# A change to a kernel

A Trainium2 kernel in raw Bass. Each change is traced through the code before it is run; then its result is given, and at the end why.

## The inputs

From the reference program:

~~~python
D_MODEL = 1024
BATCH = 1
SEQ = 256
DEPTH = 4
N_MIXERS = 3
EPS = 1e-6
SB_HEAD_DIM = 64
SB_HEADS = D_MODEL // SB_HEAD_DIM
Q_BLOCK = 128
CHUNK = 128
SG_WIDTH = D_MODEL
SG_GROUPS = 8
SG_HEAD_DIM = SG_WIDTH // SG_GROUPS
SSM_GROUP = 16
SSM_GROUPS = D_MODEL // SSM_GROUP
SSM_STATE = 64
DT_MIN = 1e-3
DT_MAX = 1e-1
D_FF = 2816
CONV_K = 3
N_A = (DEPTH + 2) // 3
N_B = (DEPTH + 1) // 3
N_C = DEPTH // 3
DEPTH_2 = 1
HEAD_DIM = 64
ROPE_DIM = HEAD_DIM // 4
ROPE_THETA = 500000.0
NORM_EPS = 1e-6
ATTN_SCALE = HEAD_DIM ** -0.5
NSA_HEADS = 8
NSA_GROUPS = 2
NSA_REP = NSA_HEADS // NSA_GROUPS
CMP_LEN = 32
CMP_STRIDE = 16
CMP_HIDDEN = 256
SEL_BLOCK = 64
SEL_TOPN = 8
WINDOW = 512
WIN_QBLOCK = 128
NSA_QCHUNK = 64
MOBA_HEADS = 8
MOBA_BLOCK = 256
MOBA_TOPK = 3
MOBA_QCHUNK = 16
PAD_MULT = 256
D_FF_2 = ((-(-8 * D_MODEL // 3)) + 255) // 256 * 256
PLE_DIM = 256
IN_COLS = sum(IN_SPLITS)
IN_CUTS = tuple(int(c) for c in np.cumsum(IN_SPLITS)[:-1])
def setup_inputs(seed=0):
    out = dict(first_inputs(seed))
    for name, value in second_inputs(seed + 1).items():
        if name != "x":
            out[name + "_2"] = value
    return out
def setup_inputs(seed=0):
    import zlib
    import numpy as np
    out = dict(_drawn_inputs(seed))
    spreads = {}
    factors = {'sg_norm_g': 2.926,
     'ssm_lam_re': 8.0,
     'ssm_log_dt': 2.749,
     'ssm_b_re': 3.601,
     'ssm_b_im': 3.583,
     'ssm_c_re': 3.63,
     'ssm_c_im': 3.501,
     'ffn_conv_b': 4.392,
     'nsa_q_gain_2': 6.33,
     'nsa_kc_gain_2': 8.0,
     'nsa_ks_gain_2': 8.0,
     'nsa_kw_gain_2': 8.0,
     'nsa_pe_k_2': 8.0,
     'nsa_pe_v_2': 3.957,
     'moba_q_gain_2': 6.347,
     'moba_k_gain_2': 7.138,
     'g_ple_2': 3.645}
    for name, (base, spread) in spreads.items():
        noise = np.random.default_rng([zlib.crc32(name.encode()), seed]).standard_normal(out[name].shape)
        drawn = base * np.exp(spread * noise) if base else spread * noise
        out[name] = __import__('jax').numpy.asarray(drawn.astype(out[name].dtype))
    for name, factor in factors.items():
        out[name] = (out[name] * factor).astype(out[name].dtype)
    return out
~~~

## The kernel

This version passes the check below. Parts that the changes do not touch are left out, as marked.

~~~python
from contextlib import ExitStack
import numpy as np
import concourse.bass as bass
from concourse import mybir
ALU = mybir.AluOpType
ACT_F = mybir.ActivationFunctionType
AX = mybir.AxisListType
F32 = mybir.dt.float32
F32R = mybir.dt.float32r
I32 = mybir.dt.int32
P = 128
T = 256
# ... lines 13 to 19 left out
NHL = 3
MAGIC = 12582912.0
SCALE = 64 ** -0.5
SEMAPHORE = {name: of for of, names in {
    "s5_prep_dve": ("s5_int", "s5_scale", "s5_par", "s5_kd", "s5_rden"),
    "s5_prep_pool": ("s5_exponent", "s5_angle", "s5_den", "s5_rows", "s5_param", "s5_iota", "s5_table", "s5_mult", "s5_bmul", "s5_bp",
                     "s5_emul", "s5_e0", "s5_e", "s5_d", "s5_zero"),
    "trig_act": ("s5_sin", "s5_abs", "s5_cos", "nsa_sin", "nsa_abs", "nsa_cos"),
    "nsa_prep_dve": ("nsa_turn", "nsa_pos", "nsa_angle", "pos_zero", "nsa_rot"),
    "const_pool": ("const", "nsa_const", "fg2", "ws_masked"),
# ... lines 30 to 36 stand in the diff
    "cmp_pe": ("dup_out", "ht_turned", "c_kv", "c_tab", "c_scores", "c_turned", "c_out"),
    "cmp_dve": ("kt2", "fl_in", "fl_cut", "hid", "kc_raw", "vc", "c_step", "kc_mean", "rope_kc", "kc", "bd", "sc_top", "c_prob", "cmp_out"),
    "cmp_act": ("fh_cut", "ht", "kc_sq", "sc_exp", "c_pc"),
    "heads_dve": ("head_out", "head_ss", "turn_mean", "vv_n", "qt_dve", "mix_out"),
    "heads_act": ("kcv", "head_sq", "qt_act", "vv_m", "mix_sig"),
    "merge_dve": ("gate_mul", "gate_sum"),
    "soft_dve": ("a_max", "a_nmax", "a_recip", "a_scale"),
    "stick_dve": ("zm", "zl", "m_sum"),
    "stick_act": ("z_exp", "ln1p", "w_exp"),
    "resid_dve": ("x_half", "x_new"),
# ... lines 47 to 59 left out
    def up(self, name, *key, by=1):
        of = SEMAPHORE.get(name, name)
        n = self.count.get(of, 0) + by
        self.count[of] = n
        assert self.value.get((name, key), n if self.final else None) == (n if self.final else None), (name, key)
        self.value[name, key] = n
        return self.handle.get(of), by
    def on(self, name, *key):
        return SEMAPHORE.get(name, name), self.value[name, key] if self.final else 0
# ... lines 69 to 71 left out
    def then_inc(self, sem, by):
        return self
# ... lines 74 to 77 left out
    def wait_ge(self, name, value):
        if self.e is not None and self.seen.get(name, 0) < value:
            self.seen[name] = value
            self.e.wait_ge(self.sig.handle[name], value)
# ... lines 82 to 113 left out
def carve(ar, off, *dims):
    n = int(np.prod(dims))
    v = ar[:, off:off + n]
    if len(dims) == 2:
        v = v.rearrange("p (a b) -> p a b", b=dims[1])
    elif len(dims) == 3:
        v = v.rearrange("p (a b c) -> p a b c", b=dims[1], c=dims[2])
    elif len(dims) == 4:
        v = v.rearrange("p (a b c d) -> p a b c d", b=dims[1], c=dims[2], d=dims[3])
    return v
def rows(w, r0, n, c0, c1):
    return w[r0:r0 + n * P, c0:c1].rearrange("(k p) n -> p k n", p=P)
def weight_plan(A):
# ... lines 127 to 141 left out
        up, dn = (A["ffn_w_up"][l], A["ffn_w_down"][l]) if l < 4 else (A["w_ffn_in_2"][0], A["w_ffn_out_2"][0])
# ... lines 143 to 145 left out
                    tile(("up", l, s, blk), rows(up, 0, 8, s * DFF + blk * 256, s * DFF + (blk + 1) * 256), 8, 256)
# ... lines 147 to 162 left out
    def second():
        win = A["w_in_2"][0]
        tile(("kc",), rows(win, 0, 8, 512, 768), 8, 256)
        for name, c0 in (("qm", 1304), ("km", 1816), ("vm", 2328), ("qn", 0), ("kvn", 768)):
# ... lines 167 to 186 left out
class Net:
    def __init__(self, nc, A, out, stack):
        self.nc, self.A, self.out = nc, A, out
        self.sig = Signals()
        self.up, self.on = self.sig.up, self.sig.on
# ... lines 192 to 201 left out
        self.ar = sb("arena", [P, 10240])
        self.ar2 = sb("arena2", [P, 9216])
# ... lines 204 to 218 left out
        self.jk = carve(self.ar, 8192, 2, D)
        self.cst = carve(self.ar2, 8192, 7, P)
        self.wsS = carve(self.ar2, 7168, 8, P)
        self.wsT = carve(self.ar2, 6144, 8, P)
# ... lines 223 to 242 left out
    def cut_hi(self, ac, key, ahead=NHL - 1):
# ... lines 244 to 334 left out
    def add_residual(self, dv, st, nxt, key):
# ... lines 336 to 350 left out
        self.rstd(dv, nxt, 1)
    def rstd(self, dv, st, t):
# ... lines 353 to 368 left out
        po.affine_select(out=self.ident[:, :], in_=self.ident[:, :], compare_op=ALU.not_equal, fill=1.0, base=0,
                         pattern=[[-1, P]], channel_multiplier=1).then_inc(*self.up("const", "ident"))
        po.memset(self.nones[:, :], -1.0).then_inc(*self.up("const", "nones"))
        po.wait_ge(*self.on("const", "nones"))
        po.affine_select(out=self.ntri[:, :], in_=self.nones[:, :], compare_op=ALU.is_ge, fill=0.0, base=0,
                         pattern=[[-1, P]], channel_multiplier=1).then_inc(*self.up("const", "ntri"))
        po.memset(self.hpi[:, :], float(np.pi / 2)).then_inc(*self.up("const", "hpi"))
        po.memset(self.mhalf[:, :], -0.5).then_inc(*self.up("const", "mhalf"))
    def setup_sp(self, sp):
# ... lines 378 to 382 left out
        pst = self.ar[:, 0:P]
        sp.dma_start(pst[0:64, :], self.A["norm_g"].rearrange("a b (k p) -> (a b k) p", p=P)).then_inc(*self.up("gains_in", by=16))
    def gains_pe(self, pe):
        pe.wait_ge(*self.on("gains_in"))
        pe.wait_ge(*self.on("const", "ident"))
        pe.transpose(self.B[0][:, 0:64], self.ar[0:64, 0:P], self.ident[0:64, 0:64]).then_inc(*self.up("gains_turned"))
# ... lines 389 to 403 left out
    def diag(self, st):
        return carve(self.ar, 2048, 2, P) if st == "second" else carve(self.ar, 8192, 2, P)
    def wait_x(self, e, st, t, j, half=False):
        if st == "stick0":
            e.wait_ge(*self.on(f"x_in{t}{j}"))
        elif half:
# ... lines 410 to 412 left out
    def norm_act(self, ac, st, gcol, more=None):
# ... lines 414 to 452 left out
    def diag_dve(self, dv, st, t):
        rs, dg = self.small("rs" + st, 6), self.diag(st)
        dv.wait_ge(*self.on("rstd", st, t))
# ... lines 456 to 458 left out
    def rstd_pool(self, po, st):
        rs = self.small("rs" + st, 6)
        for t in range(2):
# ... lines 462 to 464 left out
            po.tensor_tensor(rs[:, t:t + 1], rs[:, 2 + t:3 + t], self.mhalf[:, 0:1], ALU.pow).then_inc(*self.up("rstd", st, t))
# ... lines 466 to 491 left out
    def conv_buf(self, blk):
        return carve(self.ar, (blk % 2) * 1024, 4, 256)
    def gate_buf(self, blk):
        return carve(self.ar, 2048 + (blk % 2) * 512, 2, 256)
    def prod_buf(self, blk):
        return carve(self.ar, 3072 + (blk % 2) * 512, 2, 256)
# ... lines 498 to 504 left out
                    w = self.tile(pe, "up", l, s, blk)
# ... lines 506 to 522 left out
    def ffn_act(self, ac, l, hook=None):
# ... lines 524 to 597 left out
    def stick_bufs(self):
        m, w, ln = ([self.ar[:, o + 384 * i:o + 384 * i + 384] for i in range(n)] for o, n in ((6144, 4), (7680, 4), (9216, 2)))
        return carve(self.ar, 0, 8, 256), carve(self.ar, 2048, 8, 256), carve(self.ar, 4096, 2, D), (m, ln, w)
# ... lines 601 to 606 left out
    def stick_pe(self, pe, st, early=None):
# ... lines 608 to 649 left out
        def values(p):
# ... lines 651 to 657 left out
            elif 1 <= p < 5:
# ... lines 659 to 691 left out
    def stick_act(self, ac, st, early=None):
# ... lines 693 to 702 left out
        def fill(what, *key):
            if what == "proj":
                self.cut_hi(ac, ("proj", st, key[0]))
            elif what == "qk":
# ... lines 707 to 786 left out
    def stick_pool(self, po, st, early=None):
# ... lines 788 to 862 left out
    def gating_bufs(self):
        return (carve(self.ar, 0, 8, 256), carve(self.ar, 2048, 2, D), carve(self.ar, 4096, 8, P), carve(self.ar, 5120, 2, D),
                [self.ar[:, 7168 + i * 256:7424 + i * 256] for i in range(3)])
# ... lines 866 to 931 left out
    def gating_pool(self, po):
        ss, rs = self.small("ssg", 2), self.small("rsg", 2)
        po.wait_ge(*self.on("vg_mean"))
        po.tensor_tensor(rs, ss, self.mhalf[:, 0:2], ALU.pow).then_inc(*self.up("vg_rstd"))
    def gating_dve(self, dv, nxt):
# ... lines 937 to 961 left out
        for s in range(4):
            self.cut_lo(dv, ("gu", s))
            if s == 0:
                dv.wait_ge(*self.on("vg_rstd"))
# ... lines 966 to 974 left out
    def s5_views(self):
        v = [carve(self.ar2, 4608 + 32 * i, 32) for i in range(12)]
# ... lines 977 to 984 left out
        k["row"] = [self.ar2[0:32, 4096 + P * i:4096 + P * i + P] for i in range(4)]
        return k
    def s5_prep_bufs(self):
        a, a2 = self.ar, self.ar2
        return {"br": carve(a2, 5120, 32, 16), "bi": carve(a2, 5632, 32, 16), "Bp": a2[:, 0:4096].rearrange("p (q c i h) -> p q c i h", q=32, c=2, i=4),
                "bm": [carve(a2, 7168 + 512 * i, 32, 16) for i in range(4)], "T": carve(a, 4096, 32, 2, 64),
                "tm": [carve(a2, 2048 * i, 32, 64) for i in range(2)],
                "c": [carve(a, 4096 + 1024 * i, 8, 2, 64) for i in range(2)], "E0": [carve(a, 6144 + 1024 * i, 32, 32) for i in range(2)],
                "e0": [carve(a, 8192 + 512 * i, 32, 16) for i in range(2)], "em": [carve(t, 0, 32, 16) for t in (self.em, self.p2)],
                "TT": a[:, 4096:6144].rearrange("p (j q i n) -> p j q i n", j=4, q=4, i=4), "KP": carve(a2, 8192, 8, 4, 32), "DE": carve(a2, 8192, 8, 32),
                "KT": a[:, 9216:10240].rearrange("p (j d n) -> p j d n", j=8, d=4),
                "BM": [a[:, 6144 + 1024 * i:7168 + 1024 * i] for i in range(2)]}
    def s5_in(self):
        return self.ar2[:, 0:4096].rearrange("p (j q c s) -> p j q c s", j=8, q=4, c=2)
    def s5_out(self):
        return self.ar2[:, 4096:8192].rearrange("p (c q d h) -> p c q d h", c=2, q=32, d=4)
# ... lines 1001 to 1003 left out
    def s5_params_pool(self, po):
# ... lines 1005 to 1059 left out
        sq, p2 = carve(self.ar2, 4992, 2, 32), k["p2"]
# ... lines 1061 to 1079 left out
        po.dma_start(self.s5w.rearrange("j p n -> p j n")[:, :, 0:512],
                     self.ar[:, 4096:8192].rearrange("p (j n) -> p j n", j=8)).then_inc(*self.up("s5w_tab", by=16))
# ... lines 1082 to 1105 left out
    def s5_powers_pool(self, po):
# ... lines 1107 to 1119 left out
        po.memset(self.ar[:, 4096:6144], 0.0).then_inc(*self.up("s5_zero"))
# ... lines 1121 to 1177 left out
    def s5_prep_act(self, ac, l):
# ... lines 1179 to 1187 left out
        def at1(blk):
            if blk + 1 in self.S5_B:
# ... lines 1190 to 1193 left out
                for hf in range(2):
                    j = 2 * (blk - self.S5_K - 1) + hf
                    ac.wait_ge(*(self.on("s5_turned", 1, blk, hf) if blk in self.S5_B else self.on("s5_turned", 1, self.S5_K, 0)))
                    for g in range(2):
                        ins = ac.activation(b["BM"][hf].rearrange("p (a g h) -> p a g h", a=32, g=2)[:, :, g, :],
                                            self.ar2[:, 512 * j:512 * j + 512].rearrange("p (a h) -> p a h", h=16), ACT_F.Copy, scale=par6[:, g:g + 1])
# ... lines 1200 to 1217 left out
    def s5_prep_dve(self, dv, l):
# ... lines 1219 to 1226 left out
        def at0(blk):
            if blk == 1:
                dv.wait_ge(*self.on("s5_turned", 0, 1, 0))
                dv.tensor_copy(self.ar2[:, 4608:4704], self.B[0][:, 0:96]).then_inc(*self.up("prep_out", 0, 1))
# ... lines 1231 to 1251 left out
        def at1(blk):
# ... lines 1253 to 1255 left out
            if blk in self.S5_B:
                for hf in range(2):
                    j = 2 * (blk - self.S5_B[0]) + hf
                    dv.wait_ge(*self.on("s5_turned", 1, blk, hf))
                    ins = dv.tensor_copy(self.ar2[:, 512 * j:512 * j + 512], banks[hf][:, :])
# ... lines 1261 to 1280 left out
            if blk == self.S5_KP:
                dv.wait_ge(*self.on("s5_turned", 1, blk, 0))
                for hf in range(2):
                    ins = dv.tensor_copy(b["KP"][:, 4 * hf:4 * hf + 4, :, :].rearrange("p j q n -> p (j q n)"), banks[hf][:, :])
                ins.then_inc(*self.up("prep_out", 1, blk))
        return at0 if l == 0 else at1
    def s5_bufs(self):
        a = self.ar
        r = {"t": [carve(a, 6144 + 512 * i, 4, 2, 64) for i in range(2)], "z": [carve(a, 7168 + 512 * i, 4, 2, 64) for i in range(2)],
             "cz": [carve(a, 8192 + 512 * i, 4, 2, 64) for i in range(2)], "sz": [carve(a, 9216 + 512 * i, 4, 2, 64) for i in range(2)],
# ... lines 1291 to 1301 stand in the diff
    def glu_bank(self, hf, c, t):
        return self.B[4 - 4 * hf + 2 * t + c]
    def s5_pe(self, pe):
        U4, _, R = self.s5_bufs()
        B = self.B
        def u_slot(s):
            w = self.tile(pe, "su", s)
            if s >= 2:
                pe.wait_ge(*self.on("u_act", s - 2))
                pe.wait_ge(*self.on("u_dve", s - 2))
            if s == 0:
                ins = self.feat_major_pair(pe, w, B[4], "s5")
            else:
                for m in range(2):
# ... lines 1316 to 1322 stand in the diff
            for qq in range(4):
                for c in range(2):
                    for g in range(2):
                        o = B[j % 2][64 * g:64 * g + 64, (2 * qq + c) * 64:(2 * qq + c + 1) * 64]
                        ins = pe.matmul(o, self.s5_in()[:, j, qq, c, :], R["um"][j % 2][:, g, qq, :], start=True, stop=True)
            ins.then_inc(*self.up("drive", j))
        def read_out(j):
            toep, xc = self.s5_toep(j), self.s5_xc(j)
            cz, sz = R["cz"][j % 2], R["sz"][j % 2]
            def y(qq, i):
# ... lines 1333 to 1341 left out
            pe.wait_ge(*self.on("cz", j))
            pe.wait_ge(*self.on("sz_im", j))
            for c in range(2):
                for src in (cz, sz):
# ... lines 1346 to 1369 left out
        drive(0)
        drive(1)
        u_slot(2)
        drive(2)
        u_slot(3)
        drive(3)
        for j in range(8):
            read_out(j)
            if j < 4:
                drive(j + 4)
            if j in (4, 6):
                glu(0, (j - 4) // 2, 0)
        glu(1, 0, 0)
        glu(1, 1, 0)
        for hf in range(2):
            glu(hf, 1, 1)
            glu(hf, 0, 1)
# ... lines 1387 to 1394 stand in the diff
    def s5_load_toep(self, ac, j):
        for jj in range(4):
            ac.wait_ge(*self.on(f"s5w_t{jj}", 1))
        if j >= 2:
            ac.wait_ge(*self.on("y", j - 2))
        ac.dma_start(self.s5_toep(j).rearrange("p q i n -> p (q i n)"), self.s5w[j, :, 512:1024]).then_inc(*self.up(f"toep_in{j % 2}", j, by=16))
    def s5_expand(self, ac, j):
        _, par6, _ = self.s5_masks()
        ac.wait_ge(*self.on("s5_e", 3, 1))
        if j >= 2:
            ac.wait_ge(*self.on("y", j - 2))
        for c in range(2):
            for g in range(2):
                ins = ac.activation(self.s5_xc(j)[c][:, :, g, :], self.s5_out()[:, c, 4 * j:4 * j + 4, :, :].rearrange("p q d h -> p (q d) h"),
                                    ACT_F.Copy, scale=par6[:, g:g + 1])
        ins.then_inc(*self.up("s5_xc", j))
# ... lines 1411 to 1417 stand in the diff
    def s5_masked(self, ac, j):
        U4, _, R = self.s5_bufs()
        par, _, _ = self.s5_masks()
        ac.wait_ge(*self.on("u_act", j // 2))
        ac.wait_ge(*self.on("u_dve", j // 2))
# ... lines 1423 to 1429 stand in the diff
        for qq in own:
            for i in range(4):
                src = self.B[4 + s % 2][32 * qq:32 * qq + 32, :].rearrange("p (m c i) -> p m c i", m=2, i=4)[:, :, :, i]
                dst = U4[32 * i:32 * i + 32, 2 * s:2 * s + 2, qq, :]
                ins = e.activation(dst, src, ACT_F.Copy) if own[0] == 0 else e.tensor_copy(dst, src)
        ins.then_inc(*self.up("u_act" if own[0] == 0 else "u_dve", s))
    def s5_act(self, ac):
        _, yT, R = self.s5_bufs()
        B = self.B
        def gelu(n):
# ... lines 1440 to 1445 left out
        for j in range(3):
            self.s5_load_tab(ac, j)
# ... lines 1448 to 1451 left out
        self.cut_hi(ac, ("su", 1))
        self.s5_expand(ac, 0)
        self.s5_unfold(ac, 1, (0, 1))
        self.s5_magnitudes(ac, 0)
        self.s5_magnitudes(ac, 1)
        self.cut_hi(ac, ("su", 2))
        self.s5_expand(ac, 1)
        self.s5_unfold(ac, 2, (0, 1, 2))
        self.s5_load_tab(ac, 3)
        self.cut_hi(ac, ("su", 3))
# ... lines 1462 to 1467 stand in the diff
            if j == 3:
# ... lines 1469 to 1478 stand in the diff
                self.s5_masked(ac, j + 6)
            if j % 2 and j != 3:
                gelu(j // 2)
            if j == 4:
                self.cut_hi(ac, ("glu", 0, 0, 0))
            if j == 6:
                self.cut_hi(ac, ("glu", 0, 1, 0))
        self.cut_hi(ac, ("glu", 1, 0, 0))
        self.cut_hi(ac, ("glu", 1, 1, 0))
        for hf in range(2):
            self.cut_hi(ac, ("glu", hf, 1, 1))
            self.cut_hi(ac, ("glu", hf, 0, 1))
            for t in range(2):
                g = self.ar[:, 4096 + 512 * (2 * hf + t):4608 + 512 * (2 * hf + t)]
                ac.wait_ge(*(self.on("tile", "glu", hf, 1, 1) if t else self.on("glu_first", hf, 1, 1)))
                ac.activation(g, self.glu_bank(hf, 1, t)[:, :], ACT_F.Sigmoid).then_inc(*self.up("glu_gate", hf, t))
    def s5_pool(self, po):
        U4, _, R = self.s5_bufs()
        par, _, _ = self.s5_masks()
        for j in range(4):
            po.wait_ge(*self.on("u_act", j // 2))
            po.wait_ge(*self.on("u_dve", j // 2))
            if j >= 2:
                po.wait_ge(*self.on("drive", j - 2))
            po.tensor_tensor(R["um"][j % 2].rearrange("p g q c -> p g (q c)"),
                             U4[:, j, :, :].rearrange("p q c -> p (q c)").unsqueeze(1).to_broadcast([P, 2, 256]),
                             par.unsqueeze(2).to_broadcast([P, 2, 256]), ALU.mult).then_inc(*self.up("u_masked", j))
        for h in range(8):
            po.wait_ge(*(self.on("z_in", h + 1) if h < 7 else self.on("cz", 7)))
            po.wait_ge(*self.on("scan", h))
            if h >= 2:
                po.wait_ge(*self.on("y", h - 2))
            po.tensor_tensor(R["sz"][h % 2][:, :, 1, :], R["z"][h % 2][:, :, 0, :], self.s5_tab(h)[:, :, 1, :],
                             ALU.mult).then_inc(*self.up("sz_im", h))
    def s5_dve(self, dv, nxt):
        U4, yT, R = self.s5_bufs()
        mag4, B = self.s5_views()["mag4"], self.B
        def turn_in(n):
# ... lines 1517 to 1520 left out
            dv.wait_ge(*self.on("drive", n))
# ... lines 1522 to 1526 left out
        def turned(n):
            z, (t1, t2) = R["z"][n % 2], R["t"]
            dv.wait_ge(*self.on("bu", n))
            if n >= 2:
                dv.wait_ge(*self.on("cz", n - 2))
                dv.wait_ge(*self.on("sz_im", n - 2))
            dv.tensor_tensor(z[:, :, 0, :], t1[:, :, 0, :], t2[:, :, 1, :], ALU.add)
            dv.tensor_tensor(z[:, :, 1, :], t1[:, :, 1, :], t2[:, :, 0, :], ALU.subtract).then_inc(*self.up("z_in", n))
        def scan(n):
# ... lines 1536 to 1538 left out
            dv.tensor_tensor_scan(z, self.s5_mag(n).rearrange("p q c t -> p (q c t)"), z, 0.0, ALU.mult, ALU.add).then_inc(*self.up("scan", n))
        def turn_out(n):
            dv.wait_ge(*self.on("scan", n))
# ... lines 1542 to 1545 left out
            dv.tensor_tensor(R["cz"][n % 2], z, tab[:, :, 0:1, :].to_broadcast([P, 4, 2, 64]), ALU.mult).then_inc(*self.up("cz", n))
# ... lines 1547 to 1557 left out
        scan(0)
# ... lines 1559 to 1561 left out
        for n in range(2, 9):
            if n < 8:
                turn_in(n)
            scan(n - 1)
# ... lines 1566 to 1583 left out
        for hf in range(2):
            self.cut_lo(dv, ("glu", hf, 1, 1))
            self.cut_lo(dv, ("glu", hf, 0, 1), 2 - hf)
            for t in range(2):
                g = self.ar[:, 4096 + 512 * (2 * hf + t):4608 + 512 * (2 * hf + t)]
# ... lines 1589 to 1601 left out
        self.rstd(dv, nxt, 1)
    def nsa_views(self):
        a2 = self.ar2
        v = {"CM": carve(a2, 5632, 3, P), "CM2": carve(a2, 6016, 2, 16), "GG": carve(a2, 6048, 6, 64), "ROT": carve(a2, 6432, 2, 2, 8),
             "ROTC": carve(a2, 6464, 2, 8), "REP": carve(a2, 6480, 8, 16), "BDM": carve(a2, 6608, 8), "DUP": carve(a2, 6624, 2, P),
             "PE_T": carve(a2, 6880, 2, 16), "W2": carve(a2, 6912, 2, 2, 64), "PST": carve(a2, 7168, 2, P), "BD": carve(a2, 7424, 8, 64),
             "KC": carve(a2, 7936, 2, 64), "VC": carve(a2, 8064, 2, 64), "KCT": carve(a2, 5376, 32), "HID": carve(a2, 8208, 2, 2, 30),
             "SCR": carve(a2, 8336, 256), "PS": carve(a2, 8600, 2, 256), "FG": carve(self.ar, 6144, D), "FG2": carve(self.ar, 7168, D)}
# ... lines 1610 to 1629 left out
        po.affine_select(out=diag, in_=diag, compare_op=ALU.is_ge, fill=NEG, base=0, pattern=[[0, 2], [-1, P]], channel_multiplier=1)
        po.affine_select(out=CM2, in_=CM2, compare_op=ALU.is_ge, fill=NEG, base=-31, pattern=[[P, 2], [-16, 16]], channel_multiplier=1)
        po.affine_select(out=REP[0:16, :, :], in_=REP[0:16, :, :], compare_op=ALU.not_equal, fill=1.0, base=0,
                         pattern=[[0, 8], [-1, 16]], channel_multiplier=1)
        po.affine_select(out=BDM, in_=BDM, compare_op=ALU.is_ge, fill=0.0, base=0, pattern=[[-16, 8]],
                         channel_multiplier=1).then_inc(*self.up("nsa_const", "half"))
        po.wait_ge(*self.on("nsa_const", "half"))
        po.memset(CM2[:, :, 15:16], NEG)
        po.affine_select(out=BDM, in_=BDM, compare_op=ALU.is_ge, fill=0.0, base=15, pattern=[[16, 8]], channel_multiplier=-1)
# ... lines 1639 to 1712 left out
    def final_rstd_pool(self, po):
        rs = self.small("rsf", 4)
        po.wait_ge(*self.on("fn", 1))
        po.tensor_tensor(rs[:, 2:4], rs[:, 0:2], self.mhalf[:, 0:2], ALU.pow).then_inc(*self.up("fn_rstd"))
# ... lines 1717 to 1736 left out
    def fn_junk(self, o):
        at = (0, 512, 1024, 1536, 1792, 2048)
        return self.ar[:, at[o]:at[o + 1]]
    def final_norm_dve(self, dv):
# ... lines 1741 to 1746 left out
        dv.wait_ge(*self.on("fn_rstd"))
# ... lines 1748 to 1757 left out
    HEADS = (("qm", 12, 8), ("km", 20, 8), ("qn", 0, 8), ("kvn", 8, 4))
    SQ_USE = {(name, t): 2 * i + t for i, name in enumerate(("qm", "km", "qn", "kvn")) for t in range(2)}
    SQ_KEY = [(name, t) for name in ("qm", "km", "qn", "kvn") for t in range(2)]
    BLOCK_BANKS = {"qm": (2, 3), "km": (0, 1), "vm": (6, 7), "qn": (2, 3), "kvn": (0, 1)}
    QT_OUT = {3: ("qt_dve", 4), 4: ("qt_act", 5), 5: ("qt_dve", 6), 6: ("qt_act", 7), 0: ("qt_dve", 7), 1: ("qt_act", 7), 2: ("qt_dve", 7)}
# ... lines 1763 to 1765 left out
    def mix_views(self):
        a, a2 = self.ar, self.ar2
        v = {"QK": carve(a, 0, 2, 28, 64), "VV": carve(a, 3584, 2, 12, 64), "GT": carve(a, 5120, 2, 24),
             "SQ": [carve(a, 5184 + 512 * i, 8, 64) for i in range(3)], "RSQ": carve(a, 6720, 2, 28), "RSC": carve(a, 6784, 4, 256), "RSN": carve(a2, 4608, 4, 192),
             "QT": carve(a2, 0, 14, 256), "KT2": carve(a2, 3584, 2, 2, 256), "kcv": carve(a, 9216, 2, 256),
             "fh": self.oh[:, :, :].rearrange("p a b -> p (a b)"), "fl": self.ol[:, :, :].rearrange("p a b -> p (a b)"),
             "HT": a2[0:30, 4096:4608], "GTF": a2[0:24, 5376:5632], "OA": carve(a, 5248, 2, 16, 64), "SC": carve(a, 9600, 2, 2, 4 * 16), "PC": carve(a, 9856, 2, P),
             "PB": [a[:, 7296 + 384 * i:7680 + 384 * i] for i in range(3)], "PTB": [a[:, 8448 + 384 * i:8832 + 384 * i] for i in range(3)],
             "GZ": [[carve(a, 2048 * br + 512 * s, 2, 256) if 4 * br + s < 7 else carve(a2, 3584, 2, 256) for s in range(4)] for br in range(2)]}
# ... lines 1775 to 1781 left out
    def second_pe(self, pe):
        N, V, B = self.nsa_views(), self.mix_views(), self.B
        QK, QT, VV = V["QK"], V["QT"], V["VV"]
        def block(name):
            bk = self.BLOCK_BANKS[name]
            for s in range(2):
                w = self.tile(pe, name, s)
                if s == 0:
                    if name == "km":
                        pe.wait_ge(*self.on("kcv"))
                    if name in ("qn", "kvn"):
                        pe.wait_ge(*self.on("head_out", {"qn": "qm", "kvn": "km"}[name], 1))
# ... lines 1794 to 1799 left out
        for c in range(2):
            for g in range(2):
                ins = pe.matmul(B[4 + c][:, g * 256:(g + 1) * 256], N["DUP"][:, g, :], V["kcv"][:, c, :], start=True, stop=True)
# ... lines 1803 to 1805 left out
        block("qn")
        block("kvn")
        pe.wait_ge(*self.on("fl_cut"))
        self.heads_turn_pe(pe, V, 3, ("rope_moba",))
        self.heads_turn_pe(pe, V, 4, ("rope_moba",))
        self.heads_turn_pe(pe, V, 5, ("vv_m", 0))
        self.heads_turn_pe(pe, V, 6, ("vv_m", 1))
        w = self.tile(pe, "mix")
        pe.wait_ge(*self.on("head_out", "qn", 1))
# ... lines 1815 to 1817 left out
        self.attend_pe(pe, N, V)
# ... lines 1819 to 1824 left out
    def heads_turn_pe(self, pe, V, p, done):
        pe.wait_ge(*self.on(*done))
        for k in range(2):
            for t in range(2):
                j = 2 * p + k
                ins = pe.transpose(self.B[self.QT_OUT[p][1]][:, k * 256 + t * P:k * 256 + (t + 1) * P],
                                   V["QK"][:, t, 2 * j:2 * j + 2, :].rearrange("p a b -> p (a b)"), self.ident[:, :])
        ins.then_inc(*self.up("qt_turned", p))
# ... lines 1833 to 1865 left out
    def attend_pe(self, pe, N, V):
# ... lines 1867 to 1901 left out
        def c_turn():
            pe.wait_ge(*self.on("ht"))
            pe.wait_ge(*self.on("qt_dve", 2))
# ... lines 1905 to 1907 left out
        def c_hidden():
            pe.wait_ge(*self.on("hid"))
            pe.wait_ge(*self.on("w2_in1"))
            for c in range(2):
                for g in range(2):
                    for hf in range(2):
                        ins = pe.matmul(side[0:15, (2 * c + g) * 64:(2 * c + g) * 64 + 64], N["HID"][:, c, hf, g * 15:g * 15 + 15],
                                        N["W2"][:, c, hf, :], start=(hf == 0), stop=(hf == 1))
            ins.then_inc(*self.up("c_kv"))
        def c_tables():
            pe.wait_ge(*self.on("kc"))
            pe.transpose(side[:, 0:16], N["KC"][0:16, :, :].rearrange("p a b -> p (a b)"), self.ident[0:16, 0:16])
            pe.matmul(side[:, 128:256], N["REP"][0:16, :, :].rearrange("p a b -> p (a b)"), N["VC"][0:16, :, :].rearrange("p a b -> p (a b)"),
                      start=True, stop=True).then_inc(*self.up("c_tab"))
        def c_scores():
            pe.wait_ge(*self.on("bd"))
            pe.wait_ge(*self.on("qt_dve", 0))
            pe.wait_ge(*self.on("qt_act", 1))
            for t in range(2):
                o = side[:, t * P:(t + 1) * P].rearrange("p (g r c) -> p g r c", g=2, r=4)
                for r in range(4):
                    ins = pe.matmul(o[:, :, r, :], QT[:, r, t * P:(t + 1) * P], N["KCT"].rearrange("p (g c) -> p g c", g=2),
# ... lines 1930 to 1936 left out
        def c_values(t):
            pe.wait_ge(*(self.on("cmp_out", 0) if t else self.on("ol", "y", 3)))
            pe.matmul(side[:, :], V["PC"][:, t, :], N["BD"].rearrange("p a b -> p (a b)"), start=True,
                      stop=True).then_inc(*self.up("c_out", t))
        def compress(c, i):
            w = self.tile(pe, "cmp", c, i)
            pe.wait_ge(*self.on("qt_act", 6))
# ... lines 1944 to 1948 left out
        def gate(i, m):
            if m == 0:
                self.w_gate = self.tile(pe, "gz", i)
                pe.wait_ge(*(self.on("gz_out", i - 1) if i else self.on("qt_dve", 5)))
# ... lines 1953 to 1961 left out
        for n in range(28):
# ... lines 1963 to 1966 left out
            elif n < 20:
# ... lines 1968 to 1975 left out
            if n == 24:
                w2 = self.tile(pe, "mup", 2)
                pe.wait_ge(*self.on("a_max", 22))
                self.merge_pe(pe, w2, 2, 0)
            if 2 <= n < 26:
                middle(n - 2)
            if n >= 4:
                back(n - 4)
            if n == 0:
                mix_turn()
# ... lines 1986 to 1992 stand in the diff
                c_hidden()
            if n == self.C_TABLES:
                c_tables()
            if n == self.C_SCORES:
                c_scores()
            if n == self.C_PC:
                c_turned()
            if n in self.Y_SIDE:
                p = self.Y_SIDE[n]
                pe.wait_ge(*self.on("a_norm", {2: 3, 3: 7, 0: 19}[p]))
# ... lines 2003 to 2010 left out
    def second_act(self, ac):
        N, V, B = self.nsa_views(), self.mix_views(), self.B
# ... lines 2013 to 2015 left out
        def squares(name, h0, n):
            bk = self.BLOCK_BANKS[name]
            ac.wait_ge(*self.on("tile", name, 1))
            for t in range(2):
# ... lines 2020 to 2024 left out
                if name == "qn":
                    ac.activation(sq.rearrange("p (r g) d -> p r g d", g=2), b.rearrange("p (g r d) -> p r g d", g=2, r=4),
                                  ACT_F.Square).then_inc(*self.up("head_sq", name, t))
                elif name == "kvn":
# ... lines 2029 to 2032 left out
        def qt(p):
            ac.wait_ge(*self.on("qt_turned", p))
            ac.activation(V["QT"][:, 2 * p:2 * p + 2, :], B[self.QT_OUT[p][1]][:, :].rearrange("p (a b) -> p a b", b=256),
                          ACT_F.Copy).then_inc(*self.up("qt_act", p))
# ... lines 2037 to 2044 left out
        ac.activation(V["fh"][:, 0:960], self.ar2[:, 4608:5568], ACT_F.Copy).then_inc(*self.up("fh_cut"))
# ... lines 2046 to 2050 left out
        cuts("qn")
        squares("qn", 0, 8)
        cuts("kvn")
        self.heads_turn_act(ac, V, 4)
        self.heads_turn_act(ac, V, 6)
        squares("kvn", 8, 4)
# ... lines 2057 to 2059 left out
        self.attend_act(ac, N, V)
# ... lines 2061 to 2067 left out
    def heads_turn_act(self, ac, V, p):
        ac.wait_ge(*self.on("qt_turned", p))
        ac.activation(V["QT"][:, 2 * p:2 * p + 2, :], self.B[self.QT_OUT[p][1]][:, :].rearrange("p (a b) -> p a b", b=256),
                      ACT_F.Copy).then_inc(*self.up("qt_act", p))
    def attend_act(self, ac, N, V):
# ... lines 2073 to 2077 left out
        for n in range(28):
# ... lines 2079 to 2100 left out
            if n == self.C_HIDDEN + 1:
                ac.wait_ge(*self.on("kc_raw"))
                ac.activation(N["SCR"][0:16, 0:128].rearrange("p (a b) -> p a b", b=64), N["KC"][0:16, :, :],
# ... lines 2104 to 2135 left out
    def rope_heads(self, e, N, V, h0, n, name, out, scratch="RSC"):
        q_ = V["QK"][:, :, h0:h0 + n, :]
        c, s = (N["ROT"][:, i, :, :].unsqueeze(2).to_broadcast([P, 2, n, 8]) for i in range(2))
        u = [V[scratch][:, i, 0:16 * n].rearrange("p (t h d) -> p t h d", t=2, d=8) for i in range(4)]
        e.wait_ge(*self.on("nsa_rot"))
        self.rope(e, q_[:, :, :, 0:8], q_[:, :, :, 8:16], c, s, u, name, out)
    def scale_heads(self, e, V, h0, n):
        for t in range(2):
            q_ = V["QK"][:, t, h0:h0 + n, :]
            ins = e.tensor_tensor(q_, q_, V["RSQ"][:, t, h0:h0 + n].unsqueeze(2).to_broadcast([P, n, 64]), ALU.mult)
# ... lines 2146 to 2152 stand in the diff
                ins = po.tensor_tensor(r, r, self.mhalf[:, 0:n], ALU.pow)
            ins.then_inc(*self.up("turn_rstd", h0))
# ... lines 2155 to 2164 stand in the diff
    def second_dve(self, dv, nxt):
        N, V, B = self.nsa_views(), self.mix_views(), self.B
        QK, GG = V["QK"], N["GG"]
        def cuts(name):
            for s in range(2):
                self.cut_lo(dv, (name, s))
        def heads(name, h0, n, t, gi):
            b = B[self.BLOCK_BANKS[name][t]][:, :]
            dst = QK[:, t, h0:h0 + n, :]
            sq = V["SQ"][self.SQ_USE[name, t] % 3][:, 0:n, :]
            dv.wait_ge(*self.on("head_sq", name, t))
            if name == "qn":
                ins = dv.tensor_tensor(dst.rearrange("p (r g) d -> p r g d", g=2), b.rearrange("p (g r d) -> p r g d", g=2, r=4),
                                       GG[:, gi:gi + 1, :].unsqueeze(1).to_broadcast([P, 4, 2, 64]), ALU.mult)
            elif name == "kvn":
# ... lines 2180 to 2186 left out
            dv.tensor_reduce(V["RSQ"][:, t, h0:h0 + n], sq, AX.X, ALU.add).then_inc(*self.up("head_ss", name, t))
        def turn_mean(h0, n, last):
            rv = V["RSQ"][:, :, h0:h0 + n]
            dv.wait_ge(*self.on("head_ss", *last))
            dv.tensor_scalar(rv, rv, 1.0 / 64, EPS, ALU.mult, ALU.add).then_inc(*self.up("turn_mean", h0))
# ... lines 2192 to 2200 left out
        KT2, PE_T = V["KT2"], N["PE_T"]
# ... lines 2202 to 2210 left out
                    bias = PE_T[:, c, 8 * hf:8 * hf + 8].unsqueeze(2).to_broadcast([P, 8, 15])
                    ins = dv.tensor_tensor(V["FL"][:, c, 8 * hf:8 * hf + 8, g, :], kv[:, :, hf:hf + 15], bias, ALU.add)
        ins.then_inc(*self.up("fl_in"))
        self.cut_lo(dv, ("km", 1))
        dv.wait_ge(*self.on("fh_cut"))
        dv.tensor_tensor(V["fl"][:, 0:960], self.ar2[:, 4608:5568], V["fh"][:, 0:960].bitcast(F32), ALU.subtract).then_inc(*self.up("fl_cut"))
        for t in range(2):
            heads("km", 20, 8, t, 4)
        turn_mean(12, 16, ("km", 1))
        cuts("vm")
# ... lines 2221 to 2226 stand in the diff
        for t in range(2):
# ... lines 2228 to 2234 stand in the diff
            self.cut_lo(dv, ("mup", i))
            for s in range(2):
                gz = V["GZ"][0][i - 1 + s]
                self.gate_dve(dv, V, i, s)
                dv.wait_ge(*self.on("gate_mul", i, s))
                dv.tensor_tensor(gz, gz, V["GZ"][1][i - 1 + s], ALU.add).then_inc(*self.up("gate_sum", i - 1 + s))
            if i == 3:
                self.cut_lo(dv, ("proj", "second", 0))
            for s2 in (i - 1, i):
# ... lines 2244 to 2249 left out
    def heads_turn_dve(self, dv, V, p):
        dv.wait_ge(*self.on("qt_turned", p))
        dv.tensor_copy(V["QT"][:, 2 * p:2 * p + 2, :],
                       self.B[self.QT_OUT[p][1]][:, :].rearrange("p (a b) -> p a b", b=256)).then_inc(*self.up("qt_dve", p))
# ... lines 2254 to 2260 left out
    def attend_dve(self, dv, N, V):
        B, side, OA = self.B, self.B[7], V["OA"]
        cmf = N["CM"].rearrange("p a b -> p (a b)")
        KC, SCR, sc16 = N["KC"], N["SCR"], V["sc16"]
# ... lines 2265 to 2270 left out
        for n in range(29):
# ... lines 2272 to 2281 left out
            if n == 1:
                dv.wait_ge(*self.on("mix_turned"))
                dv.tensor_copy(V["GT"], B[3][:, 0:48].rearrange("p (t c) -> p t c", t=2)).then_inc(*self.up("mix_out"))
                dv.memset(N["KCT"], 0.0).then_inc(*self.up("c_step", 10))
# ... lines 2286 to 2289 left out
            if n - 1 == self.C_TURN:
                dv.wait_ge(*self.on("ht_turned"))
                dv.tensor_copy(N["HID"], side[:, 0:128].rearrange("p (c h n) -> p c h n", c=2, h=2)[:, :, :, 0:30]).then_inc(*self.up("hid"))
            if n - 1 == self.C_HIDDEN:
# ... lines 2294 to 2296 left out
                dv.tensor_copy(N["VC"][0:15, :, :], bv[:, 1, :, :]).then_inc(*self.up("vc"))
# ... lines 2298 to 2301 left out
            if n == self.C_ROPE:
                dv.wait_ge(*self.on("kc_rstd"))
                step(dv.tensor_tensor(k_, k_, rsq.unsqueeze(2).to_broadcast([16, 2, 64]), ALU.mult), 1)
                step(dv.tensor_tensor(k_, k_, N["GG"][0:16, 5:6, :].to_broadcast([16, 2, 64]), ALU.mult), 2)
                c, s = (N["ROTC"][0:16, i:i + 1, :].to_broadcast([16, 2, 8]) for i in range(2))
                u = [SCR[0:16, 130 + 16 * i:146 + 16 * i].rearrange("p (a b) -> p a b", b=8) for i in range(4)]
                self.rope(dv, k_[:, :, 0:8], k_[:, :, 8:16], c, s, u, "rope_kc", ("kc",))
            if n - 1 == self.C_TABLES:
                dv.wait_ge(*self.on("c_tab"))
                for g in range(2):
                    dv.tensor_copy(N["KCT"][64 * g:64 * g + 64, 16 * g:16 * g + 16], side[64 * g:64 * g + 64, 0:16])
                for g in range(2):
                    ins = dv.tensor_tensor(N["BD"][:, 4 * g:4 * g + 4, :], side[:, 128 + g * 64:192 + g * 64].unsqueeze(1).to_broadcast([P, 4, 64]),
                                           N["BDM"][:, 4 * g:4 * g + 4].unsqueeze(2).to_broadcast([P, 4, 64]), ALU.mult)
                ins.then_inc(*self.up("bd"))
            if n - 1 == self.C_SCORES:
                dv.wait_ge(*self.on("c_scores"))
                for t in range(2):
                    ins = dv.tensor_tensor(sc16[:, 8 * t:8 * t + 8, :], side[:, P * t:P * t + P].rearrange("p (r c) -> p r c", c=16),
                                           N["CM2"][:, t:t + 1, :].to_broadcast([P, 8, 16]), ALU.add)
# ... lines 2322 to 2335 left out
            elif n < 20 and n % 2 == 0:
# ... lines 2337 to 2384 left out
    def ple_bufs(self):
        return carve(self.ar, 512, 2, D), carve(self.ar, 2560, 2, D)
# ... lines 2387 to 2465 left out
    def gpsimd(self, po):
        self.setup_pool(po)
        self.rstd_pool(po, "stick0")
        self.stick_pool(po, "stick0", self.early_pool(po))
        self.rstd_pool(po, "ffn0")
        self.s5_params_pool(po)
        self.rstd_pool(po, "gate")
        self.gating_pool(po)
        self.rstd_pool(po, "ffn1")
        self.s5_powers_pool(po)
        self.rstd_pool(po, "s5")
        self.s5_pool(po)
        self.rstd_pool(po, "ffn2")
        self.rstd_pool(po, "stick1")
        self.stick_pool(po, "stick1")
        self.rstd_pool(po, "ffn3")
        self.nsa_prep_pool(po)
        self.rstd_pool(po, "second")
        self.final_rstd_pool(po)
        self.second_pool(po)
        self.rstd_pool(po, "ffn4")
        self.rstd_pool(po, "ple")
# ... lines 2488 to 2512 left out
    def vector(self, dv):
        self.lo_done = 0
        self.rstd(dv, "stick0", 0)
        self.gains_dve(dv)
        self.rstd(dv, "stick0", 1)
# ... lines 2518 to 2598 left out
~~~

## The check

Each version is built for the chip and then run in the instruction-level simulator with its race detector on. The run must end, and the outputs must be finite and agree with the reference within bounds. A version can fail by a data race, a semaphore race, a deadlock, NaN or inf, wrong values, a read of memory that it has not written, or a refusal by the build. The simulator fills memory that was never written with NaN and refuses most reads of bytes that still belong to an earlier tile.

## Change 1, to the kernel above

~~~diff
--- before.py
+++ after.py
@@ -30,7 +30,7 @@
     "gating_dve": ("vg_mean", "vg_sq1", "vg_scaled", "sg_mid", "sg_prod"),
     "gating_act": ("vg", "vg_sq", "gu_out"),
     "norm_dve": ("part", "scaled", "x_norm", "fn", "fn_sum"),
-    "rstd_pool": ("rstd", "fn_rstd", "vg_rstd", "turn_rstd", "kc_rstd", "heads_scaled", "rope_pool", "rope_pool2", "rope_moba", "rope_nsa"),
+    "rstd_pool": ("rstd", "fn_rstd", "vg_rstd", "turn_rstd", "kc_rstd", "heads_scaled", "rope_pool", "rope_pool2", "rope_pool3", "rope_moba", "rope_nsa"),
     "prep_turned_pe": ("gains_turned", "cv_turned", "ws_turned", "s5_turned", "pe_turned", "p_turned"),
     "prep_out_dve": ("gains", "gains2", "conv_in", "sg_ws", "prep_out"),
     "mix_pe": ("mix_turned",),
@@ -1291,11 +1291,11 @@
              "um": [a[:, 3072 + 512 * i:3584 + 512 * i].rearrange("p (g q c) -> p g q c", g=2, q=4) for i in range(2)]}
         return carve(a, 0, 8, 4, 64), a[:, 2048:2560].rearrange("p (a b) -> p a b", b=256), r
     def s5_tab(self, j):
-        return carve((self.ar2, self.ar2, self.ar)[j % 3], (8192, 8704, 2560)[j % 3], 4, 2, 64)
+        return carve(self.ar if j == 2 else self.ar2, (8192, 8704, 2560)[j] if j < 3 else 512 * (j - 1), 4, 2, 64)
     def s5_toep(self, j):
         return carve(self.ar, 4096 + 512 * (j % 2), 4, 4, 32)
     def s5_mag(self, j):
-        return carve(self.ar2, 512 * j, 4, 2, 64)
+        return carve(self.ar2, 512 * (j % 2), 4, 2, 64)
     def s5_xc(self, j):
         return [(t[:, 0:512] if j % 2 else self.ar[:, 5120 + 512 * c:5632 + 512 * c]).rearrange("p (a g h) -> p a g h", g=2, h=16)
                 for c, t in enumerate((self.em, self.p2))]
@@ -1316,7 +1316,7 @@
                     ins = self.feat_major(pe, w, m, 8, B[4 + s % 2][:, m * 256:(m + 1) * 256], self.xh, self.xl)
             ins.then_inc(*self.up("tile", "su", s))
         def drive(j):
-            pe.wait_ge(*self.on("u_masked", j))
+            pe.wait_ge(*self.on("u_masked" if j < 4 else "u_masked_act", j))
             pe.wait_ge(*self.on("prep_out", 1, self.S5_B[-1]))
             if j >= 2:
                 pe.wait_ge(*self.on("bu", j - 2))
@@ -1387,8 +1387,7 @@
     def s5_load_tab(self, ac, j):
         ac.wait_ge(*self.on("s5w_tab"))
         if j >= 3:
-            ac.wait_ge(*self.on("cz", j - 3))
-            ac.wait_ge(*self.on("sz_im", j - 3))
+            ac.wait_ge(*self.on("drive", j - 1))
         else:
             ac.wait_ge(*self.on("s5_toep", 1, 1))
         ac.dma_start(self.s5_tab(j).rearrange("p q c t -> p (q c t)"), self.s5w[j, :, 0:512]).then_inc(*self.up(f"tab_in{j % 3}", j, by=16))
@@ -1411,7 +1410,7 @@
     def s5_magnitudes(self, ac, j):
         _, par6, _ = self.s5_masks()
         mg, m4 = self.s5_mag(j), self.s5_views()["mag4"]
-        ac.wait_ge(*self.on("drive", j))
+        ac.wait_ge(*(self.on("scan", j - 2) if j >= 2 else self.on("drive", j)))
         for c in range(2):
             ac.activation(mg[:, :, c, 1:64], m4[:, 4 * j:4 * j + 4].unsqueeze(2).to_broadcast([P, 4, 63]), ACT_F.Copy)
         ac.activation(mg[:, :, :, 0], par6[:, 0:1].unsqueeze(2).to_broadcast([P, 4, 2]), ACT_F.Copy, scale=0.0).then_inc(*self.up("s5_mag", j))
@@ -1423,7 +1422,7 @@
         ac.wait_ge(*self.on("drive", j - 2))
         for g in range(2):
             ins = ac.activation(R["um"][j % 2][:, g, :, :], U4[:, j, :, :], ACT_F.Copy, scale=par[:, g:g + 1])
-        ins.then_inc(*self.up("u_masked", j))
+        ins.then_inc(*self.up("u_masked_act", j))
     def s5_unfold(self, e, s, own):
         U4, _, _ = self.s5_bufs()
         e.wait_ge(*self.on("tile", "su", s))
@@ -1462,6 +1461,7 @@
         self.s5_magnitudes(ac, 2)
         self.s5_masked(ac, 4)
         self.s5_unfold(ac, 3, (0, 1, 2))
+        self.s5_load_tab(ac, 4)
         self.s5_magnitudes(ac, 3)
         self.s5_masked(ac, 5)
         for j in range(8):
@@ -1469,10 +1469,10 @@
                 gelu(1)
             if j < 6:
                 self.s5_load_toep(ac, j + 2)
-            if j < 4:
-                self.s5_load_tab(ac, j + 4)
             if j < 6:
                 self.s5_expand(ac, j + 2)
+            if j < 3:
+                self.s5_load_tab(ac, j + 5)
             if j < 4:
                 self.s5_magnitudes(ac, j + 4)
             if j < 2:
@@ -1986,7 +1986,9 @@
             if n in self.TURN:
                 p = self.TURN[n]
                 pe.wait_ge(*self.on("ht"))
-                self.heads_turn_pe(pe, V, p, (("rope_nsa",), ("qt_dve", 0), ("qt_act", 1))[p])
+                if p == 2:
+                    pe.wait_ge(*self.on("rope_nsa", 1))
+                self.heads_turn_pe(pe, V, p, (("rope_nsa", 0), ("qt_dve", 0), ("qt_act", 1))[p])
             if n == self.C_TURN:
                 c_turn()
             if n == self.C_HIDDEN:
@@ -2146,7 +2148,7 @@
         return ins
     def second_pool(self, po):
         N, V = self.nsa_views(), self.mix_views()
-        for h0, n in ((12, 16), (0, 12)):
+        for h0, n in ((12, 16), (0, 8), (8, 4)):
             po.wait_ge(*self.on("turn_mean", h0))
             for t in range(2):
                 r = V["RSQ"][:, t, h0:h0 + n]
@@ -2155,10 +2157,12 @@
             po.wait_ge(*self.on("turn_rstd", h0))
             self.scale_heads(po, V, h0, n).then_inc(*self.up("heads_scaled", h0))
             po.wait_ge(*self.on("heads_scaled", h0))
-            if h0:
+            if h0 == 12:
                 self.rope_heads(po, N, V, 12, 16, "rope_pool", ("rope_moba",))
+            elif h0 == 0:
+                self.rope_heads(po, N, V, 0, 8, "rope_pool2", ("rope_nsa", 0), "RSN")
             else:
-                self.rope_heads(po, N, V, 0, 12, "rope_pool2", ("rope_nsa",), "RSN")
+                self.rope_heads(po, N, V, 8, 4, "rope_pool3", ("rope_nsa", 1), "RSN")
         po.wait_ge(*self.on("kc_mean"))
         rsq = N["SCR"][0:16, 128:130]
         po.tensor_tensor(rsq, rsq, self.mhalf[0:16, 0:2], ALU.pow).then_inc(*self.up("kc_rstd"))
@@ -2221,6 +2225,7 @@
         cuts("qn")
         for t in range(2):
             heads("qn", 0, 8, t, 0)
+        turn_mean(0, 8, ("qn", 1))
         cuts("kvn")
         self.heads_turn_dve(dv, V, 3)
         self.heads_turn_dve(dv, V, 5)
@@ -2228,7 +2233,7 @@
             heads("kvn", 8, 4, t, 1)
             bv = B[t][:, :].rearrange("p (a k h d) -> p a k h d", a=2, k=2, h=2)
             dv.tensor_copy(V["VV"][:, t, 0:4, :].rearrange("p (a h) d -> p a h d", h=2), bv[:, :, 1, :, :]).then_inc(*self.up("vv_n", t))
-        turn_mean(0, 12, ("kvn", 1))
+        turn_mean(8, 4, ("kvn", 1))
         self.cut_lo(dv, ("mix",))
         self.attend_dve(dv, N, V)
         for i in (1, 3):
~~~

### Trace

1. Hunks in order.
 - `SEMAPHORE`: `rope_pool3` joins group `rstd_pool`.
 - `s5_tab`: j=0,1,2 keep ar2 8192, ar2 8704, ar 2560; j=3..7 go to ar2 1024, 1536, 2048, 2560, 3072. `s5_mag`: ar2 0 or 512.
 - `drive`: j≥4 waits `u_masked_act`.
 - `s5_load_tab`: `cz`/`sz_im` of j-3 replaced by `drive` j-1.
 - `s5_magnitudes`: j≥2 waits `scan` j-2. `s5_masked`: increments `u_masked_act`.
 - `s5_act`: table 4 loaded before magnitudes 3; tables 5..7 in trips 0..2, after the expand.
 - `attend_pe`: p=2 also waits `rope_nsa` 1; p=0 waits `rope_nsa` 0.
 - `second_pool`: heads (12,16), (0,8), (8,4); scratch RSN for the last two.
 - `second_dve`: `turn_mean(0, 8)` after qn, `turn_mean(8, 4)` after kvn.

2. Table bytes. `s5_in` is ar2 0:4096 with 512 columns per j, and `drive(j)` reads columns 512j to 512j+511. Table 3 writes 1024:1536, which is drive 2's slice, and waits `drive` 2. Table 4 writes 1536:2048 and waits drive 3. Table 7 writes 3072:3584 and waits drive 6. Each slice is dead when its load is issued. No table slot is used twice, so dropping `cz` and `sz_im` removes no needed order on memory. `s5_out` starts at 4096 and is clear of it.

3. Magnitude bytes. Mag 0 (0:512) waits drive 0 and mag 1 (512:1024) waits drive 1. Mag 2 overwrites mag 0 after `scan` 0, whose instruction reads `s5_mag(0)` and carries the increment. Mag 7 waits scan 5. Tables begin at 1024, so the two sets do not meet. The scan's own wait on `s5_mag` stands in left-out lines and its key is unchanged.

4. Do two loads now fly on one semaphore? `tab_in0` serves j=0,3,6. The Trainium skill's DMA page warns that two DMAs in flight on one semaphore let a wait pass early. Formerly `cz` j-3 proved that load j-3 had landed. Now load 3 waits drive 2, and `drive(2)` has `pe.wait_ge(*self.on("bu", j - 2))`, so bu 0. `turned` waits `bu` and then combines t1 and t2, so bu 0 follows the products of `turn_in(0)`, which use table 0. The table wait itself is in left-out lines 1517 to 1526, but the products cannot be formed without it. Load 4 follows bu 1, load 5 bu 2, load 6 bu 3 and load 7 bu 4. In each case load j-3 has been waited for by DVE first. Pool reads `s5_tab(h)` behind `z_in` h+1 and `scan` h, or `cz` 7, and takes no printed wait on `tab_in`. The semaphore stays sound.

5. Deadlock, first trips. ACT reaches `s5_load_tab(ac, 3)` after unfold 2. Drive 2 needs bu 0 and u_masked 2; Pool gives that after u_act 1, u_dve 1 and drive 0, all earlier. Then comes `cut_hi` su 3, then mag 2 waiting scan 0. DVE's scan 0 needs mag 0, already issued. Even if DVE has work on su 3 before it, ACT's half of that cut precedes mag 2. Masked 4 needs drive 2, and unfold 3 needs tile su 3. Load 4 needs drive 3: PE runs it after u_slot 3, with u_masked 3 and bu 1. Mag 3 waits scan 1, which in DVE trip n=2 follows `turn_in(2)` (drive 2, table 2). All are available.

6. Middle and last trips. ACT j=0: toep 2 and expand 2 wait y 0. Load 5 waits drive 4, which PE issues after `read_out(0)` with u_masked_act 4 (done) and bu 2. Mag 4 waits scan 2, in DVE n=3, needing table 3, drive 3 and mag 2. Masked 6 waits drive 4. ACT j=1: load 6 waits drive 5, whose mask 5 was issued before the loop; mag 5 waits scan 3, in n=4, needing drive 4, table 4 and mag 3. ACT j=2: load 7 waits drive 6, mask 6 from j=0; mag 6 waits scan 4, needing table 5 and mag 4. ACT j=3: mag 7 waits scan 5, in n=6, needing table 6, drive 6 and mag 5. Every edge points backwards, and tables 0..7 are each loaded once.

7. Mask semaphore. Pool increments `u_masked` for j=0..3 and ACT increments `u_masked_act` for 4..7; drive selects on `j < 4`. One engine now feeds each name. The um slot for j=4 was read by drive 2, which `s5_masked` waits for. The new name needs one more semaphore; the skill gives 256 per core, and the total cannot be formed from the printed lines.

8. Second half, DVE. `turn_mean(0, 8, ("qn", 1))` waits head_ss qn 1 and scales RSQ[:, :, 0:8], both t written. `head_out`, `head_ss` and `turn_mean` share `heads_dve`, so Pool's wait on turn_mean 0 also covers the QK writes of qn. The kvn `heads` calls write RSQ columns 8:12 and QK heads 8:12, disjoint from what Pool then changes in 0:8. `turn_mean(8, 4)` touches 8:12 only.

9. Does the earlier rope hit live bytes in RSN? RSN is ar2 4608:5376, inside 4608:5568, which `fh_cut` and `fl_cut` read. Both are before `turn_mean(0, 8)`: DVE waits `fh_cut`, issues `fl_cut`, then km, vm and qn. The turn_mean wait on head_ss qn 1 follows those on DVE. HT ends at 4608 and KCT starts at 5376, so neither is touched.

10. RSN reused by n=8, then n=4. Views are 128 and 64 columns of 192, matching 2·n·8. The second rope starts after Pool waits heads_scaled 8, whose value in `rstd_pool` lies above that of rope_nsa 0, so the first rope has finished. That also meets the GPSIMD page's caution about cores running apart. `pow` uses mhalf 0:8 and 0:4, narrower than the 0:16 already used. All operands are SBUF.

11. PE turns. p=0 reads heads 0..3 and waits rope_nsa 0. p=1 reads heads 4..7 behind qt_dve 0, which follows p=0's turn. p=2 reads heads 8..11, with rope_nsa 1 waited explicitly, and qt_act 1 frees bank 7. Could another place still ask for `rope_nsa` with no key? `self.value[name, key]` would fail there, but no printed line does so.

12. OA (ar 5248:7296) overlaps RSQ at 6720. Could an OA write now beat Pool's use of RSQ 8:12? Column 6720 is t=1, head 7. With NSA heads numbered from 0, sliding and selected attention for it needs keys from p=2, hence rope_nsa 1. `c_values` waits `ol` y 3, late in the loop. The numbering and the OA writes are partly left out, so a little doubt remains.

13. Weighing. No printed line shows a fault. The riskiest new access is table 3's DMA into ar2 1024, sharing `tab_in0` with table 0; it is closed by `ac.wait_ge(*self.on("drive", j - 1))` together with drive's wait on `bu` j-2. The remaining risk sits in left-out lines: keyless waits, the semaphore total and OA overlap. The forecast is a pass.

Verdict before the run: it passes the check (chance of passing: 84 in 100).

### Result

The version passed the check.

## Why change 1 passed

A near version failed with a semaphore race:

~~~text
SemaphoreRace: PE (I-10757) waits for semaphore $200 u_masked >= 4, which can be met by Pool (I-1047) (incremented it to 4) and also by Activation (I-2145) (incremented it to 5): on hardware the wait may pass after either.
~~~

From that version to this one:

~~~diff
--- before.py
+++ after.py
@@ -1317,5 +1317,5 @@
             ins.then_inc(*self.up("tile", "su", s))
         def drive(j):
-            pe.wait_ge(*self.on("u_masked", j))
+            pe.wait_ge(*self.on("u_masked" if j < 4 else "u_masked_act", j))
             pe.wait_ge(*self.on("prep_out", 1, self.S5_B[-1]))
             if j >= 2:
@@ -1423,5 +1423,5 @@
         for g in range(2):
             ins = ac.activation(R["um"][j % 2][:, g, :, :], U4[:, j, :, :], ACT_F.Copy, scale=par[:, g:g + 1])
-        ins.then_inc(*self.up("u_masked", j))
+        ins.then_inc(*self.up("u_masked_act", j))
     def s5_unfold(self, e, s, own):
         U4, _, _ = self.s5_bufs()
~~~

The easiest break was the count behind `drive(3)`. Pool masks j=0 to 3 and ACT masks j=4 to 7. In the near version both raised `u_masked`, so PE's wait for 4 could be met by Pool's fourth increment or, with Pool's still missing, by ACT's first. That is the message: `u_masked >= 4`, Pool "incremented it to 4", Activation "to 5". PE could then read `um[1]` before Pool had filled it for j=3 (consequence not run).

In the kernel before the change, `s5_load_tab(ac, 3)` waited `sz_im` 0. Pool raises that only after its four masks, and the load stands before `s5_masked(ac, 4)` on ACT. The change replaces that wait with `drive` 2, which proves only Pool's mask 2. `s5_masked(ac, 4)` also waits only `drive` 2 and the unfold marks, and `scan` 0 does not need mask 3. So nothing orders ACT's increment after Pool's fourth, nor after PE's wait for 4.

This version needs no such order: `ins.then_inc(*self.up("u_masked_act", j))` and `"u_masked" if j < 4 else "u_masked_act"` give each engine its own count. The rule, that an increment which a wait does not count, but which can meet the wait in place of one it counts, must be ordered after the wait or after the increments it counts, fits the message and the check.

The table DMAs still share three semaphores; `drive` j-1 reaches `bu` j-3, so load j-3 has landed.

The trace in hindsight. The forecast was right. Step 7 decided it: "One engine now feeds each name." It did not say why that became necessary, though. Step 2 closed the dropped waits for memory and step 4 for the table semaphores, but neither noticed that `sz_im` 0 had also ordered Pool's fourth mask before ACT's first. Step 12 rested partly on left-out OA writes and a guess at head numbering; steps 3 and 4 leaned on left-out waits in the scan and `turn_in`, and step 7 left the semaphore total open. The pass settles that no keyless `rope_nsa` wait fails, that the semaphores fit and, for the simulator, that the OA overlap raised no error. It does not settle the OA overlap for the chip.

To carry over. When a change drops a wait before an instruction that increments a semaphore shared by two engines, check whether that wait was what ordered the two engines' increments; if so, and if nothing else orders the uncounted increment after the wait on the count or after the increments it counts, restore such an order or give each engine a separate name.
